# A change to a kernel

A Trainium2 kernel in raw Bass. Each change is traced through the code before it is run; then its result is given, and at the end why.

## The inputs

From the reference program:

~~~python
D_MODEL = 1024
BATCH = 1
SEQ = 1024
DEPTH = 1
N_MEM = 256
MEM_HEADS = 4
MEM_HEAD_DIM = D_MODEL // MEM_HEADS
HEAD_DIM = 64
SWA_HEADS = D_MODEL // HEAD_DIM
SWA_KV_HEADS = 4
WINDOW = 128
BLOCK = 128
REL_BUCKETS = 32
REL_MAX_DIST = 128
CONV_WIDTH = D_MODEL
CONV_K = 3
D_FF = 2816
EPS = 1e-6
NEG_INF = -1e30
POS_PAD = 1 << 30
Q_WIDTH = SWA_HEADS * HEAD_DIM
KV_WIDTH = SWA_KV_HEADS * HEAD_DIM
IN_WIDTHS = (Q_WIDTH, KV_WIDTH, KV_WIDTH, CONV_WIDTH, CONV_WIDTH, CONV_WIDTH, D_MODEL, D_MODEL)
IN_WIDTH = Q_WIDTH + 2 * KV_WIDTH + 3 * CONV_WIDTH + 2 * D_MODEL
kernel_name = "hybrid_gated_swa_shortconv_macaron"
_drawn_inputs = setup_inputs
def setup_inputs(seed: int = 0) -> dict:
    key = jax.random.key(seed)
    ks = jax.random.split(key, 24)
    f32 = jnp.float32
    def dense(k, shape, fan_in):
        return jax.random.normal(k, shape, f32) * (fan_in ** -0.5)
    def gain(k, shape):
        return 1.0 + 0.05 * jax.random.normal(k, shape, f32)
    L = DEPTH
    x = jax.random.normal(ks[0], (BATCH, SEQ, D_MODEL), f32)
    mem = jax.random.normal(ks[1], (BATCH, N_MEM, D_MODEL), f32)
    offsets = jax.random.randint(ks[2], (BATCH, 1), 0, 1024, dtype=jnp.int32)
    positions = offsets + jnp.arange(SEQ, dtype=jnp.int32)[None, :]
    return {
        "x": x,
        "mem": mem,
        "positions": positions,
        "rel_bias": 0.5 * jax.random.normal(ks[3], (REL_BUCKETS, SWA_HEADS), f32),
        "ffn1_norm": gain(ks[4], (L, D_MODEL)),
        "ffn1_w_gu": dense(ks[5], (L, D_MODEL, 2 * D_FF), D_MODEL),
        "ffn1_w_down": dense(ks[6], (L, D_FF, D_MODEL), D_FF),
        "mix_norm": gain(ks[7], (L, D_MODEL)),
        "w_in": dense(ks[8], (L, D_MODEL, IN_WIDTH), D_MODEL),
        "sinks": 0.5 * jax.random.normal(ks[9], (L, SWA_HEADS), f32),
        "conv_w": dense(ks[10], (L, CONV_K, CONV_WIDTH), CONV_K),
        "w_out": dense(ks[11], (L, D_MODEL, D_MODEL), D_MODEL),
        "xattn_norm": gain(ks[12], (L, D_MODEL)),
        "mem_norm": gain(ks[13], (L, D_MODEL)),
        "xattn_wq": dense(ks[14], (L, D_MODEL, D_MODEL), D_MODEL),
        "xattn_wkv": dense(ks[15], (L, D_MODEL, 2 * D_MODEL), D_MODEL),
        "xattn_wo": dense(ks[16], (L, D_MODEL, D_MODEL), D_MODEL),
        "ffn2_norm": gain(ks[17], (L, D_MODEL)),
        "ffn2_w_gu": dense(ks[18], (L, D_MODEL, 2 * D_FF), D_MODEL),
        "ffn2_w_down": dense(ks[19], (L, D_FF, D_MODEL), D_FF),
        "final_norm": gain(ks[20], (D_MODEL,)),
    }
def setup_inputs(seed=0):
    import zlib
    import numpy as np
    out = dict(_drawn_inputs(seed))
    spreads = {}
    factors = {'sinks': 8.0, 'xattn_norm': 8.0, 'mem_norm': 8.0, 'ffn2_norm': 3.254}
    for name, (base, spread) in spreads.items():
        noise = np.random.default_rng([zlib.crc32(name.encode()), seed]).standard_normal(out[name].shape)
        drawn = base * np.exp(spread * noise) if base else spread * noise
        out[name] = __import__('jax').numpy.asarray(drawn.astype(out[name].dtype))
    for name, factor in factors.items():
        out[name] = (out[name] * factor).astype(out[name].dtype)
    return out
~~~

## The kernel

This version passes the check below. Parts that the changes do not touch are left out, as marked.

~~~python
from contextlib import ExitStack
import numpy as np
import concourse.bass as bass
from concourse import mybir
F32, F32R, I32 = mybir.dt.float32, mybir.dt.float32r, mybir.dt.int32
ALU, ACT, AX = mybir.AluOpType, mybir.ActivationFunctionType, mybir.AxisListType
P = 128
D, S, F, M = 1024, 1024, 2816, 256
HALF = 512
DT, FT, NB = D // P, F // P, S // P
HEADS, KVH, HD = 16, 4, 64
MEM_HEADS, MHD = 4, 256
# ... lines 13 to 17 left out
POS_PAD = 1 << 30
POS_HIGH = 1 << 16
POS_ROW = P + S
KV_BLOCKS, FFN_BLOCKS, QKV_BLOCKS, CONV_BLOCKS, Q_BLOCKS, O_BLOCKS = 16, 3 * FT, 12, 48, 8, 8
KV0 = 0
FFN1 = KV0 + KV_BLOCKS
# ... lines 24 to 35 left out
POS_STEPS = 18
def need(eng, sem, n):
    if isinstance(n, int) and n <= 0:
        return
    eng.wait_ge(sem, n + CREDIT)
def stand(eng, passed):
    eng.sem_inc(passed, 1)
def hs(h):
    return slice(h * HALF, (h + 1) * HALF)
def build(nc, xT, memT, weights, gains, conv_w, table, onehot, sinks, positions, out):
    with ExitStack() as ctx:
# ... lines 47 to 68 left out
        qkv = sb("qkv", [P, QKV_BLOCKS, S])
        wsp = sb("wsp", [P, 2, 2, 1024], F32R)
        raw = sb("raw", [P, 2, 1024])
        rstd = sb("rstd", [P, S])
        sq = sb("sq", [P, 2, HALF])
        memh, act, gate, up, bias, sc, vst, mrg, cu, cv, kx, vx, qx, sx, px = overlay(
            [("memh", [P, 2, DT, M], F32R)],
            [("act", [P, 2, S], F32R), ("gate", [P, S], F32), ("up", [P, S], F32)],
            [("bias", [P, 4, HALF], F32),
             ("sc", [P, 4, 2, 258], F32),
             ("vst", [P, 2, P], F32)],
            [("mrg", [P, 2, S], F32R), ("cu", [P, S + 2], F32), ("cv", [P, S], F32)],
            [("kx", [P, 2, 2, M], F32R), ("vx", [P, 2, 2, MHD], F32R), ("qx", [P, 2, 2, 2, 256], F32R),
             ("sx", [P, 2, HALF], F32), ("px", [P, 2, 2, 2, 256], F32R)])
        gn = sb("gn", [P, 6, DT])
        cw = sb("cw", [P, DT, 3])
        ident = sb("ident", [P, P])
        ones = sb("ones", [P, P])
        snk = sb("snk", [P, HEADS])
        tab = sb("tab", [BUCKETS + 1, HEADS])
        epst = sb("epst", [P, 1])
        nmx = sb("nmx", [P, 4, 2])
        rs = sb("rs", [P, 4, 2])
        rden = sb("rden", [P, 4, 2])
# ... lines 93 to 103 stand in the diff
        mem = qkv[:, 4:6, :].rearrange("p a (b m) -> p (a b) m", m=M)
        kvT = qkv[:, 0:4, :].rearrange("p a (b m) -> p (a b) m", m=M)
        vnat = qkv[:, 9:11, :]
        kmem = qkv[:, 8:10, :].rearrange("p a (b m) -> p (a b) m", m=M)
        vmem = qkv[:, 10:12, :]
        cC, cB, cG, cA = (qkv[:, 8 + n, :] for n in range(4))
        acc = x[:, 0:4, :].rearrange("p a (b k) -> p (a b) k", k=2 * P)
        prod = x[:, 4:8, :].rearrange("p a (b k) -> p (a b) k", k=2 * P)
        krow = bias[:, 0, :].rearrange("p (c k) -> p c k", c=2)
        rel, hit = bias[:, 1, 0:2 * P], bias[:, 1, 2 * P:4 * P]
        bkt, one_of = bias[:, 2, 0:2 * P], bias[:, 2, 2 * P:4 * P]
        qcol = bias[:, 3, 0:2]
        trow = sc[:, 0:2, :, :].rearrange("p a h k -> p (a h k)")
        def square(bi, half, k):
            return sq[:, k % 2, :] if bi == 0 else qkv[:, k, hs(half)]
        psA = psum("psA", [P, 2, HALF])
        psB = psum("psB", [P, 2, HALF])
        psD = psum("psD", [P, 4, HALF])
        def psS(n):
            return psA[:, n % 4, :] if n % 4 < 2 else psB[:, n % 4 - 2, :]
        def psQ(n):
            return psA[:, n % 2, :] if n % 4 != 2 else psB[:, 0, :]
        psV = psB[:, 1, 0:P]
        def psT(n):
            return psD[:, n % 2, :]
        def psO(n):
            return psD[:, 2 + n % 2, :]
        bias_dram = nc.dram_tensor("bias_dram", (NB * REGION,), F32)
# ... lines 132 to 134 left out
        pos_dram = nc.dram_tensor("pos_dram", (2 * POS_ROW,), F32)
        const_in = sem("const_in")
        mem_in = sem("mem_in")
        x_in = sem("x_in")
        out_done = sem("out_done")
        tab_in = sem("tab_in")
        vrow_out = sem("vrow_out")
        bias_made = sem("bias_made")
        pos_in = sem("pos_in")
        pos_halves = sem("pos_halves")
        pos_saved = sem("pos_saved")
# ... lines 146 to 155 left out
        vrow_mm, vrow_cp = sem("vrow_mm"), sem("vrow_cp")
# ... lines 157 to 163 left out
        half_done = csem("half_done", "pe")
        d_full = csem("d_full", "pe")
        ss_full = csem("ss_full", "pe")
        a_read, b_read = csem("a_read", "dve"), csem("b_read", "dve")
        x_added = csem("x_added", "dve")
        h_high = csem("h_high", "act")
        h_low = csem("h_low", "dve")
        sq_made = csem("sq_made", "act")
# ... lines 172 to 199 left out
        m_sq, m_ss, m_root, m_rstd = sem("m_sq"), sem("m_ss"), sem("m_root"), sem("m_rstd")
        m_turned, m_copied = sem("m_turned"), sem("m_copied")
# ... lines 202 to 227 left out
        def _(sp):
            def fetch(n, s):
                sp.dma_start(raw[:, s, :], weights[n, :, :] if isinstance(n, int)
                             else weights[bass.ds(n, 1), :, :].rearrange("a p n -> p (a n)")).then_inc(raw_in[s], 16)
# ... lines 232 to 259 left out
        def _(pool):
            credits(pool, "pool")
            pool.memset(ident[:, :], 0.0).then_inc(setup, 1)
            pool.memset(ones[:, :], 1.0).then_inc(setup, 1)
# ... lines 264 to 267 left out
            def split(n, s, i):
# ... lines 269 to 271 left out
                pool.tensor_scalar(wsp[:, s, 0, :], raw[:, s, :], 1.0, 0.0, ALU.mult, ALU.add).then_inc(w_high, 1)
                need(pool, w_high, n + 1)
                pool.tensor_tensor(wsp[:, s, 1, :], raw[:, s, :], wsp[:, s, 0, :].bitcast(F32),
                                   ALU.subtract).then_inc(w_ready, 1)
            def normalise(parts, ring, u):
                need(pool, inverted, u + 1)
                stand(pool, pool_passed)
                for hh, part in enumerate(parts):
                    ins = pool.tensor_scalar(part, part, rden[:, ring, hh:hh + 1], 0.0, ALU.mult, ALU.add)
                ins.then_inc(normed, 1)
# ... lines 282 to 287 left out
            def general_bias(b):
                base = 1 + BLOCK_STEPS * b
                n = 0
                def step(ins):
                    nonlocal n
                    n += 1
                    ins.then_inc(gen, 1)
                    pool.wait_ge(gen, base + n)
                    stand(pool, pool_passed)
                pool.dma_start(krow, bass.AP(pos_dram, b * P, [[0, P], [POS_ROW, 2], [1, 2 * P]])
                               ).then_inc(rows_in, 16)
                with nc.allow_non_contiguous_dma(reason="a position per partition"):
                    pool.dma_start(qcol, bass.AP(pos_dram, P + b * P, [[1, P], [POS_ROW, 2]])).then_inc(rows_in, 16)
# ... lines 301 to 313 left out
                with pool.Fori(0, BUCKETS + 1) as r:
                    at = base + n + 4 * r
                    pool.tensor_scalar(one_of, bkt, 0.0, 1.0, ALU.is_equal, ALU.mult).then_inc(gen, 1)
                    pool.wait_ge(gen, at + 1)
                    stand(pool, pool_passed)
                    pool.tensor_tensor(prod, one_of.rearrange("p (a k) -> p a k", a=1).to_broadcast([P, HEADS, 2 * P]),
                                       trow[:, bass.ds(r * HEADS, HEADS)].rearrange("p (h a) -> p h a", a=1)
                                       .to_broadcast([P, HEADS, 2 * P]), ALU.mult).then_inc(gen, 1)
                    pool.wait_ge(gen, at + 2)
                    pool.tensor_tensor(acc, acc, prod, ALU.add).then_inc(gen, 1)
                    pool.tensor_scalar(bkt, bkt, -1.0, 0.0, ALU.add, ALU.add).then_inc(gen, 1)
# ... lines 325 to 331 left out
            pool.wait_ge(pos_halves, POS_STEPS)
            pool.wait_ge(bias_made, 16 * 6)
            pool.wait_ge(pos_saved, 16 * 4)
# ... lines 335 to 345 left out
            def swa_slot(i, t):
                if r := prepared(i, t, 1):
                    g, b, par, pr = r
# ... lines 349 to 351 left out
                    pool.tensor_tensor(qs[:, 1, 4 * pr:4 * pr + 4, :], qkv[:, 4 * pr:4 * pr + 4, blk],
                                       qs[:, 0, 4 * pr:4 * pr + 4, :].bitcast(F32), ALU.subtract).then_inc(qs_low, 1)
                if r := unit(i, t - 1):
                    u, b, par, j = r
# ... lines 356 to 369 left out
        def _(pe):
# ... lines 371 to 378 left out
            def column(n, s, bank, read, use, first=None):
                need(pe, w_ready, n + 1)
                for half in range(2):
                    need(pe, read, 2 * use + half - 1)
                    for k in range(DT):
                        if first is not None:
                            first(half, k)
                        ins = three(bank[:, half, :], wtile(s, k), [h[:, part, k, hs(half)] for part in range(2)],
                                    k == 0, k == DT - 1)
                    ins.then_inc(half_done, 1)
            def rows(n, s, dn, rhs, ready=None):
                need(pe, w_ready, n + 1)
                for r in range(16):
                    half, m = r // 8, r % 8
                    if ready is not None and m == 0:
                        ready(half)
                    need(pe, x_added, 16 * dn + r - 3)
                    ins = three(psD[:, r % 4, :], wtile(s, m), rhs(half), True, True)
                    ins.then_inc(half_done if m == 7 else d_full, 1)
            def boundary(bi):
# ... lines 399 to 410 stand in the diff
            pe.matmul(psD[0:HEADS, 0, 0:RUN], tab[:, :], hot, start=True, stop=True).then_inc(vrow_mm, 1)
            pe.wait_ge(setup, 4)
            for k in range(DT):
                pe.wait_ge(m_sq, k + 1)
                pe.matmul(psD[:, 1, 0:M], ones[:, :], sq[:, k % 2, 0:M], start=(k == 0), stop=(k == DT - 1)
                          ).then_inc(m_ss, 1)
            pe.wait_ge(m_low, DT)
            def kv_block(n, s, bank, read, use):
                need(pe, w_ready, n + 1)
                need(pe, read, use)
                for k in range(DT):
# ... lines 422 to 439 stand in the diff
                return u - 4
            def ffn(n0, a0, b0, d0, bi):
                def act_rhs(half):
                    return [act[:, part, hs(half)] for part in range(2)]
                def act_ready(t):
                    def wait(half):
                        need(pe, act_low, 2 * t + half + 1)
                    return wait
                t0 = FFN1_T if bi == 0 else FFN2_T
                column(n0, n0, psA, a_read, use_a(a0), first=boundary(bi))
                need(pe, root, 2 * bi + 2)
                column(n0 + 1, n0 + 1, psB, b_read, use_b(b0))
                def body(t, n, s):
                    column(n, s, psA, a_read, use_a(a0) + t)
                    rows(n + 1, s + 1, d0 + t - 1, act_rhs, act_ready(t0 + t - 1))
                    column(n + 2, s, psB, b_read, use_b(b0) + t)
                with pe.Fori(0, (FT - 2) // 2) as i:
                    body(2 * i + 1, n0 + 2 + 6 * i, n0)
# ... lines 458 to 466 stand in the diff
            need(pe, root, 4)
            column(QKV0 + 1, 1, psB, b_read, use_b(QKV_B))
            with pe.Fori(1, QKV_BLOCKS // 2) as i:
                column(QKV0 + 2 * i, 0, psA, a_read, use_a(QKV_A) + i)
                column(QKV0 + 2 * i + 1, 1, psB, b_read, use_b(QKV_B) + i)
            need(pe, a_read, 2 * use_a(CONV_A))
            need(pe, b_read, 2 * use_b(CONV_B))
            need(pe, x_added, 16 * CONV_D)
            def swa_slot(i, t):
                if r := prepared(i, t, 2):
                    g, b, par, pr = r
# ... lines 478 to 480 left out
                if r := unit(i, t + 1):
                    u, b, par, j = r
# ... lines 483 to 489 left out
                if r := unit(i, t - 3):
                    u, b, par, j = r
# ... lines 492 to 496 left out
                    for slot in range(2):
                        ins = three(psO(j)[:, 0:256], [vv[:, part, slot, pr * P:(pr + 1) * P] for part in range(2)],
                                    [pt[:, j % 2, part, slot, :] for part in range(2)], slot == 0, slot == 1)
                    ins.then_inc(pv_done, 1)
                if r := unit(i, t - 1):
                    u, b, par, j = r
                    need(pe, normed, u + 1)
                    need(pe, pt_low, u - 1)
                    for slot in range(2):
                        for hh in range(2):
                            ins = pe.transpose(psT(j)[:, slot * 256 + hh * P:slot * 256 + (hh + 1) * P],
                                               sc[:, j % 4, hh, slot * P:(slot + 1) * P], ident[:, :])
                    ins.then_inc(turned, 1)
# ... lines 510 to 542 left out
            def xattn_head(hd):
                need(pe, x_added, 16 * (O_D + 2 * hd))
                need(pe, kxl, 2 * hd + 2)
                def qk(v):
# ... lines 547 to 549 left out
                    for qb in range(2):
                        for kt in range(2):
                            ins = three(psS(v)[:, qb * 256:(qb + 1) * 256],
                                        [qx[:, v % 2, part, kt, qb * P:(qb + 1) * P] for part in range(2)],
                                        [kx[:, part, kt, :] for part in range(2)], kt == 0, kt == 1)
                    ins.then_inc(qk_done, 1)
                def turn(v):
# ... lines 557 to 559 left out
                    for mt in range(2):
                        for qb in range(2):
                            ins = pe.transpose(psT(v)[:, mt * 256 + qb * P:mt * 256 + (qb + 1) * P],
                                               sx[:, v % 2, qb * 256 + mt * P:qb * 256 + (mt + 1) * P], ident[:, :])
                    ins.then_inc(turned, 1)
                def pv(v):
# ... lines 566 to 568 left out
                    for dt in range(2):
                        for mt in range(2):
                            ins = three(psO(v)[:, dt * 256:(dt + 1) * 256],
                                        [vx[:, part, mt, dt * P:(dt + 1) * P] for part in range(2)],
                                        [px[:, v % 2, part, mt, :] for part in range(2)], mt == 0, mt == 1)
                    ins.then_inc(pv_done, 1)
# ... lines 575 to 583 left out
                for kk in range(2):
                    rows(O0 + 2 * hd + kk, kk, O_D + 2 * hd + kk, lambda half: [
                        h[:, part, bass.ds(2 * hd + kk, 1), hs(half)].rearrange("p a s -> p (a s)")
                        for part in range(2)])
            with pe.Fori(0, MEM_HEADS) as hd:
                xattn_head(hd)
            ffn(FFN2, FFN2_A, FFN2_B, FFN2_D, 3)
            need(pe, b_read, 2 * (use_b(FFN2_B) + FT))
            for half in range(2):
                for k in range(DT):
                    squares(4, half, k)
        @block.scalar
        def _(act_e):
            e = act_e
            credits(e, "act")
# ... lines 599 to 609 stand in the diff
                e.activation(memh[:, 0, k, :], mem[:, k, :], ACT.Copy, scale=gn[:, 4, k:k + 1]).then_inc(m_high, 1)
                if k >= 2:
                    e.wait_ge(m_ss, k - 1)
                e.activation(sq[:, k % 2, 0:M], mem[:, k, :], ACT.Square).then_inc(m_sq, 1)
            e.wait_ge(m_ss, DT)
            e.wait_ge(vec_setup, 2)
            e.activation(rstd[:, 0:M], psD[:, 1, 0:M], ACT.Sqrt, bias=epst[:, 0:1], scale=1.0 / D).then_inc(m_root, 1)
            def bias_by_distance():
                e.wait_ge(vrow_cp, 1)
                e.dma_start(bass.AP(vrow_dram, 0, [[RUN, HEADS], [1, RUN]]), vrow).then_inc(vrow_out, 16)
            def bias_shifted():
                e.wait_ge(vrow_out, 16)
                e.dma_start(bass.AP(bias_dram, REGION, [[ROWLEN + 1, P], [1, ROWLEN]]),
                            bass.AP(vrow_dram, 0, [[0, P], [1, ROWLEN]])).then_inc(bias_made, 16)
                e.wait_ge(setup, 4)
                for q in range(4):
                    e.dma_start(region(0, 0, P, P + q * 4 * RUN, [[RUN, 4], [1, P]]),
                                negt.rearrange("p (a k) -> p a k", a=1).to_broadcast([P, 4, P])
                                ).then_inc(bias_made, 16)
            def bias_block0():
# ... lines 630 to 670 stand in the diff
                        need(e, a_read, 2 * (a0 - 4 + t) + half + 1)
                        e.activation(gate[:, hs(half)], gate[:, hs(half)], ACT.Silu).then_inc(silu_done, 1)
                    for half in range(2):
                        need(e, act_mid, 2 * (t0 + t) + half + 1)
# ... lines 675 to 680 stand in the diff
            e.dma_start(x_dram[:, :, :], x[:, :, :]).then_inc(x_saved, 16)
            e.wait_ge(x_saved, 16)
            need(e, h_low, 32)
            e.wait_ge(tables_done, 1)
            need(e, a_read, 2 * 32)
            need(e, b_read, 2 * 32)
            def swa_slot(i, t):
                if r := prepared(i, t, 3):
                    g, b, par, pr = r
                    need(e, v_turned, g + 1)
                    need(e, pv_done, 4 * g - 4)
                    e.activation(vv[:, 0, par, pr * P:(pr + 1) * P], psV, ACT.Copy).then_inc(vv_high, 1)
                if r := unit(i, t):
                    u, b, par, j = r
                    need(e, maxed, u + 1)
                    for hh in range(2):
                        part = sc[:, j % 4, hh, 0:2 * P + 1]
                        ins = e.activation(part, part, ACT.Exp, bias=nmx[:, j % 4, hh:hh + 1],
                                           accum_out=rs[:, j % 4, hh:hh + 1])
                    ins.then_inc(exp_done, 1)
                if r := prepared(i, t, 0):
                    g, b, par, pr = r
                    blk = bass.ds(b * P, P)
                    need(e, qk_done, 4 * g - 4)
                    stand(e, act_passed)
                    e.activation(qs[:, 0, 4 * pr:4 * pr + 4, :], qkv[:, 4 * pr:4 * pr + 4, blk], ACT.Copy
                                 ).then_inc(qs_high, 1)
                    for kh in range(2):
                        own = slice(kh * HD, (kh + 1) * HD)
                        e.activation(kz[own, 0, pr, kh, par, :], qkv[own, 8 + pr, blk], ACT.Copy).then_inc(kz_high, 1)
                    need(e, v_turned, g - 1)
                    stand(e, act_passed)
                    e.activation(vst[:, pr, :], qkv[:, 10 + pr, blk], ACT.Copy).then_inc(vst_made, 1)
                if r := unit(i, t - 2):
                    u, b, par, j = r
# ... lines 716 to 719 left out
                if r := unit(i, t - 4):
                    u, b, par, j = r
                    need(e, pv_done, u + 1)
                    stand(e, act_passed)
                    for hh in range(2):
                        ins = e.activation(qkv[hh * HD:(hh + 1) * HD, j, bass.ds(b * P, P)],
                                           psO(j)[hh * HD:(hh + 1) * HD, hh * P:(hh + 1) * P], ACT.Copy)
                    ins.then_inc(o_out, 1)
# ... lines 728 to 730 left out
            def conv_tile(t):
# ... lines 732 to 737 left out
                for half in range(2):
                    need(e, b_read, 2 * (CONV_B - 4 + 2 * t + 1) + half + 1)
                    e.activation(cG[:, hs(half)], cG[:, hs(half)], ACT.Sigmoid).then_inc(conv_s, 1)
                for half in range(2):
                    need(e, a_read, 2 * (CONV_A - 4 + 3 * t + 2) + half + 1)
                    e.activation(cA[:, hs(half)], cA[:, hs(half)], ACT.Sigmoid).then_inc(conv_s, 1)
                for half in range(2):
                    need(e, act_mid, 2 * (CONV_T + t) + half + 1)
                    e.activation(mrg[:, 0, hs(half)], cB[:, hs(half)], ACT.Copy).then_inc(act_high, 1)
# ... lines 747 to 749 left out
            e.dma_start(qkv[:, 8:12, :], kv_dram[:, :, :]).then_inc(kv_back, 16)
# ... lines 751 to 754 left out
            def xattn_head(hd):
                need(e, qk_done, 64 + 4 * hd)
                stand(e, act_passed)
                e.activation(kx[:, 0, :, :], kmem[:, bass.ds(2 * hd, 2), :], ACT.Copy).then_inc(kxs, 1)
                need(e, pv_done, 64 + 4 * hd)
                stand(e, act_passed)
                e.activation(vx[:, 0, :, :], vmem[:, :, bass.ds(hd * MHD, MHD)], ACT.Copy).then_inc(kxs, 1)
                def queries(v):
                    need(e, qk_done, 64 + 4 * hd + v - 1)
                    stand(e, act_passed)
                    e.activation(qx[:, v % 2, 0, :, :], qkv[:, bass.ds(2 * hd, 2), v * 256:(v + 1) * 256], ACT.Copy,
                                 scale=MHD ** -0.5).then_inc(qs_high, 1)
                def exps(v):
# ... lines 768 to 770 left out
                    for qb in range(2):
                        part = sx[:, v % 2, qb * 256:(qb + 1) * 256]
                        ins = e.activation(part, psS(v)[:, qb * 256:(qb + 1) * 256], ACT.Exp,
                                           bias=nmx[:, v, qb:qb + 1], accum_out=rs[:, v, qb:qb + 1])
                    ins.then_inc(exp_done, 1)
                def high(v):
                    u = 64 + 4 * hd + v
                    need(e, turned, u + 1)
                    need(e, pv_done, u - 1)
                    e.activation(px[:, v % 2, 0, :, :].rearrange("p s k -> p (s k)"), psT(v), ACT.Copy
                                 ).then_inc(pt_high, 1)
                def outp(v):
                    need(e, pv_done, 64 + 4 * hd + v + 1)
                    stand(e, act_passed)
                    e.activation(h[:, 0, bass.ds(2 * hd, 2), v * 256:(v + 1) * 256],
                                 psO(v).rearrange("p (d q) -> p d q", d=2), ACT.Copy).then_inc(xo_high, 1)
                queries(0)
                queries(1)
                for v in range(6):
# ... lines 790 to 793 left out
                    if 0 <= v - 1 < 4:
                        high(v - 1)
                    if 0 <= v - 2 < 4:
                        outp(v - 2)
            with e.Fori(0, MEM_HEADS) as hd:
# ... lines 799 to 802 left out
            for half in range(2):
                for k in range(0, DT, 4):
                    e.wait_ge(outs, 8 * half + k + 4)
                    e.dma_start(out[:, k:k + 4, hs(half)], qkv[:, k:k + 4, hs(half)]).then_inc(out_done, 16)
            e.wait_ge(out_done, 16 * 4)
        @block.vector
        def _(v_e):
            e = v_e
            credits(e, "dve")
            e.memset(tab[BUCKETS:BUCKETS + 1, :], NEG_INF).then_inc(vec_setup, 1)
            e.memset(epst[:, :], EPS).then_inc(vec_setup, 1)
            e.wait_ge(vrow_mm, 1)
            e.tensor_copy(vrow, psD[0:HEADS, 0, 0:RUN]).then_inc(vrow_cp, 1)
            e.wait_ge(const_in, 48)
            for k in range(DT):
                e.wait_ge(m_high, k + 1)
# ... lines 819 to 865 stand in the diff
                e.scalar_tensor_tensor(out=h[:, 1, k, hs(half)], in0=x[:, k, hs(half)], scalar=gn[:, gain, k:k + 1],
                                       in1=h[:, 0, k, hs(half)].bitcast(F32), op0=ALU.mult, op1=ALU.subtract
                                       ).then_inc(h_low, 1)
            def rstds(bi):
                for half in range(2):
                    need(e, root, 2 * bi + half + 1)
                    e.reciprocal(rstd[:, hs(half)], rstd[:, hs(half)]).then_inc(rstd_made, 1)
                need(e, rstd_made, 2 * bi + 2)
            def add(n, dn, r, scale):
                half, m = r // 8, r % 8
                if m == 7:
                    need(e, half_done, 2 * n + half + 1)
                else:
                    need(e, d_full, 14 * dn + 7 * half + m + 1)
                need(e, x_added, 16 * dn + r - 15)
                e.scalar_tensor_tensor(out=x[:, m, hs(half)], in0=psD[:, r % 4, :], scalar=scale,
                                       in1=x[:, m, hs(half)], op0=ALU.mult, op1=ALU.add).then_inc(x_added, 1)
            def boundary(bi, n, dn, scale, gain):
                for r in range(17):
                    if r < 16:
                        add(n, dn, r, scale)
# ... lines 887 to 897 stand in the diff
                    n = n0 + 3 * t - 1 if not isinstance(t, int) else n0
                    for half in range(2):
                        need(e, half_done, 2 * n + half + 1)
                        e.tensor_tensor(gate[:, hs(half)], psA[:, half, :], rstd[:, hs(half)], ALU.mult
                                        ).then_inc(a_read, 1)
                def ups(t):
                    for half in range(2):
                        need(e, half_done, 2 * (n0 + 3 * t + 1) + half + 1)
                        e.tensor_tensor(up[:, hs(half)], psB[:, half, :], rstd[:, hs(half)], ALU.mult
                                        ).then_inc(b_read, 1)
                        need(e, b_read, b1 + 2 * t + half + 1)
                        need(e, silu_done, 2 * (s0 + t) + half + 1)
                        e.tensor_tensor(up[:, hs(half)], up[:, hs(half)], gate[:, hs(half)], ALU.mult
                                        ).then_inc(act_mid, 1)
                    for half in range(2):
                        need(e, act_high, 2 * (t0 + t) + half + 1)
                        need(e, act_mid, 2 * (t0 + t) + half + 1)
                        e.tensor_tensor(act[:, 1, hs(half)], up[:, hs(half)], act[:, 0, hs(half)].bitcast(F32),
# ... lines 916 to 921 stand in the diff
                        add(n0 + 3 * t, dn0 + t - 1, r, 0.5)
                    ups(t)
            ffn(FFN1, 0, FFN1_T, FFN1_D)
            boundary(1, QKV0 - 1, FFN1_D + FT - 1, 0.5, 1)
            def project(i, n0, scale=None):
                for par, (bank, read) in enumerate(((psA, a_read), (psB, b_read))):
                    for half in range(2):
                        need(e, half_done, 2 * (n0 + 2 * i + par) + half + 1)
                        dst = qkv[:, bass.ds(2 * i + par, 1), hs(half)].rearrange("p a s -> p (a s)")
                        if scale is None:
                            e.tensor_tensor(dst, bank[:, half, :], rstd[:, hs(half)], ALU.mult).then_inc(read, 1)
                        else:
# ... lines 934 to 939 stand in the diff
            with e.Fori(DT // 2, QKV_BLOCKS // 2) as i:
                project(i, QKV0)
            need(e, a_read, 2 * 32)
            need(e, b_read, 2 * 32)
            e.wait_ge(x_saved, 16)
            e.wait_ge(tables_done, 1)
            for g in range(2):
                e.memset(kz[g * HD:(g + 1) * HD, :, :, 1 - g, :, :].bitcast(F32), 0.0).then_inc(vec_setup, 1)
# ... lines 948 to 950 left out
            def swa_slot(i, t):
                if r := unit(i, t):
                    u, b, par, j = r
# ... lines 954 to 958 left out
                    e.tensor_tensor(sc[:, j % 4, :, 0:2 * P], psQ(j).rearrange("p (h k) -> p h k", h=2),
                                    bias[:, j % 4, :].rearrange("p (h k) -> p h k", h=2), ALU.add).then_inc(scored, 1)
                if r := unit(i, t - 1):
                    u, b, par, j = r
                    need(e, exp_done, u + 1)
                    e.reciprocal(rden[:, j % 4, :], rs[:, j % 4, :]).then_inc(inverted, 1)
                if r := unit(i, t):
                    u, b, par, j = r
# ... lines 967 to 970 left out
                if r := prepared(i, t, 1):
                    g, b, par, pr = r
                    for kh in range(2):
                        own = slice(kh * HD, (kh + 1) * HD)
                        need(e, kz_high, 2 * g + kh + 1)
                        e.tensor_tensor(kz[own, 1, pr, kh, par, :], qkv[own, 8 + pr, bass.ds(b * P, P)],
                                        kz[own, 0, pr, kh, par, :].bitcast(F32), ALU.subtract).then_inc(kz_low, 1)
                if r := prepared(i, t - 1, 3):
                    g, b, par, pr = r
                    need(e, vv_high, g + 1)
                    e.tensor_tensor(vv[:, 1, par, pr * P:(pr + 1) * P], psV,
                                    vv[:, 0, par, pr * P:(pr + 1) * P].bitcast(F32), ALU.subtract).then_inc(vv_low, 1)
                if r := unit(i, t - 3):
                    u, b, par, j = r
# ... lines 985 to 993 left out
            def conv_tile(t, peeled):
# ... lines 995 to 998 left out
                def scaled(dst, bank, read, n):
                    for half in range(2):
                        need(e, half_done, 2 * n + half + 1)
                        e.tensor_tensor(dst[:, hs(half)], bank[:, half, :], rstd[:, hs(half)], ALU.mult
                                        ).then_inc(read, 1)
# ... lines 1004 to 1006 left out
                for half in range(2):
                    need(e, b_read, 2 * B + half + 1)
                    seg = cu[:, 2 + half * HALF:2 + (half + 1) * HALF]
                    e.tensor_tensor(seg, seg, cC[:, hs(half)], ALU.mult).then_inc(conv_v, 1)
# ... lines 1011 to 1014 left out
                for tap in (1, 2):
                    for half in range(2):
# ... lines 1017 to 1021 left out
                        e.scalar_tensor_tensor(out=cv[:, hs(half)], in0=cu[:, tap + half * HALF:tap + (half + 1) * HALF],
                                               scalar=cwt[:, :, tap:tap + 1].rearrange("p a b -> p (a b)"),
                                               in1=cv[:, hs(half)], op0=ALU.mult, op1=ALU.add).then_inc(conv_v, 1)
                scaled(cB, psA, a_read, n + k)
                need(e, a_read, 2 * (A + 1) + 2)
                for half in range(2):
                    need(e, conv_v, v + 4 + half + 1)
                    e.tensor_tensor(cB[:, hs(half)], cB[:, hs(half)], cv[:, hs(half)], ALU.mult).then_inc(conv_v, 1)
                scaled(cG, psB, b_read, n + k + 1)
                for half in range(2):
                    need(e, conv_s, 6 * t + 2 + half + 1)
                    need(e, conv_v, v + 6 + half + 1)
                    e.tensor_tensor(cB[:, hs(half)], cB[:, hs(half)], cG[:, hs(half)], ALU.mult).then_inc(conv_v, 1)
                scaled(cA, psA, a_read, n + k + 2)
                att = qkv[:, t, :] if isinstance(t, int) else qkv[:, bass.ds(t, 1), :].rearrange("p a s -> p (a s)")
                for half in range(2):
                    need(e, conv_s, 6 * t + 4 + half + 1)
                    e.tensor_tensor(cA[:, hs(half)], cA[:, hs(half)], att[:, hs(half)], ALU.mult).then_inc(conv_v, 1)
                for half in range(2):
                    need(e, conv_v, v + 10 + half + 1)
                    e.tensor_tensor(cB[:, hs(half)], cB[:, hs(half)], cA[:, hs(half)], ALU.add).then_inc(act_mid, 1)
                for half in range(2):
# ... lines 1044 to 1046 left out
                    e.tensor_tensor(mrg[:, 1, hs(half)], cB[:, hs(half)], mrg[:, 0, hs(half)].bitcast(F32),
                                    ALU.subtract).then_inc(act_low, 1)
# ... lines 1049 to 1056 left out
            def xattn_head(hd, last):
                need(e, kxs, 2 * hd + 1)
                e.tensor_tensor(kx[:, 1, :, :], kmem[:, bass.ds(2 * hd, 2), :], kx[:, 0, :, :].bitcast(F32),
                                ALU.subtract).then_inc(kxl, 1)
                need(e, kxs, 2 * hd + 2)
                e.tensor_tensor(vx[:, 1, :, :], vmem[:, :, bass.ds(hd * MHD, MHD)], vx[:, 0, :, :].bitcast(F32),
                                ALU.subtract).then_inc(kxl, 1)
                def queries(v):
                    need(e, qs_high, 2 * NB + 4 * hd + v + 1)
                    e.scalar_tensor_tensor(out=qx[:, v % 2, 1, :, :],
                                           in0=qkv[:, bass.ds(2 * hd, 2), v * 256:(v + 1) * 256],
                                           scalar=MHD ** -0.5, in1=qx[:, v % 2, 0, :, :].bitcast(F32),
                                           op0=ALU.mult, op1=ALU.subtract).then_inc(xq_low, 1)
# ... lines 1070 to 1084 left out
                def outp(v):
                    need(e, xo_high, 4 * hd + v + 1)
                    dst = h[:, :, bass.ds(2 * hd, 2), v * 256:(v + 1) * 256]
                    e.tensor_tensor(dst[:, 1, :, :], psO(v).rearrange("p (d q) -> p d q", d=2),
                                    dst[:, 0, :, :].bitcast(F32), ALU.subtract).then_inc(xo_low, 1)
# ... lines 1090 to 1111 left out
            for half in range(2):
                for k in range(DT):
                    e.scalar_tensor_tensor(out=qkv[:, k, hs(half)], in0=x[:, k, hs(half)],
                                           scalar=gn[:, 5, k:k + 1], in1=rstd[:, hs(half)],
                                           op0=ALU.mult, op1=ALU.mult).then_inc(outs, 1)
# ... lines 1117 to 1154 left out
        "xT": tiles(x[0].T), "memT": tiles(mem[0].T), "weights": np.concatenate(blocks, 0), "gains": gains,
# ... lines 1156 to 1175 left out
~~~

## The check

Each version is built for the chip and then run in the instruction-level simulator with its race detector on. The run must end, and the outputs must be finite and agree with the reference within bounds. A version can fail by a data race, a semaphore race, a deadlock, NaN or inf, wrong values, a read of memory that it has not written, or a refusal by the build. The simulator fills memory that was never written with NaN and refuses most reads of bytes that still belong to an earlier tile.

## Change 1, to the kernel above

~~~diff
--- before.py
+++ after.py
@@ -93,11 +93,10 @@
         hot = qkv[0:BUCKETS + 1, 6, 0:RUN]
         vrow = qkv[0:HEADS, 7, 0:RUN]
         negt = qkv[:, 8, 0:P]
-        ipos = qkv[0:1, 2, :].bitcast(I32)
-        ihalf = qkv[0:1, 3:5, :].bitcast(I32)
-        fpos = (qkv[0:1, 6, :], qkv[0:1, 11, :])
+        ipos = qkv[0:1, 5, :].bitcast(I32)
+        work = (qkv[0:1, 4, :], qkv[0:1, 11, :])
+        fpos = (qkv[0:1, 6, :], qkv[0:1, 7, :])
         fpad = (qkv[0:1, 8, P:2 * P], qkv[0:1, 8, 2 * P:3 * P])
-        fdiff = qkv[0:1, 3:5, 0:S - 1]
         odd = sb("odd", [1, 4])
         steps = sb("steps", [1, NB])
         flags = sb("flags", [1, 1 + NB], I32)
@@ -399,12 +398,13 @@
                 def first(half, k):
                     r = 16 * bi + 8 * half + k
                     need(pe, h_low, r + 1)
-                    squares(bi, half, k)
+                    if bi > 0:
+                        squares(bi, half, k)
                 return first
             def squares(bi, half, k):
                 r = 16 * bi + 8 * half + k
                 need(pe, sq_made, r + 1)
-                pe.matmul(psB[:, half, :], ones[:, :], square(bi, half, k), start=(k == 0), stop=(k == DT - 1)
+                pe.matmul((psD if bi == 0 else psB)[:, half, :], ones[:, :], square(bi, half, k), start=(k == 0), stop=(k == DT - 1)
                           ).then_inc(ss_full, 1)
             pe.wait_ge(tab_in, 32)
             pe.wait_ge(vec_setup, 1)
@@ -422,18 +422,25 @@
                     ins = three(bank[:, 0, 0:M], wtile(s, k), [memh[:, part, k, :] for part in range(2)],
                                 k == 0, k == DT - 1)
                 ins.then_inc(half_done, 2)
-            with pe.Fori(0, KV_BLOCKS // 2) as i:
-                kv_block(2 * i, 0, psA, a_read, i)
-                kv_block(2 * i + 1, 1, psB, b_read, i)
-            need(pe, a_read, 8)
-            need(pe, b_read, 8)
-            for t in range(DT):
+            def turn_values(t):
+                need(pe, (a_read, b_read)[t % 2], (DT + t) // 2 + 1)
                 for mt in range(2):
                     n = 2 * t + mt
                     if n >= 2:
                         pe.wait_ge(m_copied, n - 1)
                     pe.transpose(psD[:, 2 + n % 2, 0:P], kvT[:, DT + t, mt * P:(mt + 1) * P], ident[:, :]
                                  ).then_inc(m_turned, 1)
+            for n in range(KV_BLOCKS):
+                kv_block(n, n % 2, (psA, psB)[n % 2], (a_read, b_read)[n % 2], n // 2)
+                if n == 0:
+                    pe.wait_ge(vrow_cp, 1)
+                if n == DT:
+                    pe.wait_ge(m_root, 1)
+                squares(0, n // DT, n % DT)
+                if n >= DT + 2:
+                    turn_values(n - DT - 2)
+            turn_values(DT - 2)
+            turn_values(DT - 1)
             def use_a(u):
                 return u - 4
             def use_b(u):
@@ -458,9 +465,9 @@
                     body(2 * i + 2, n0 + 5 + 6 * i, n0 + 1)
                 body(FT - 1, n0 + 2 + 3 * (FT - 2), n0)
                 rows(n0 + 3 * FT - 1, n0 + 1, d0 + FT - 1, act_rhs, act_ready(t0 + FT - 1))
-            pe.wait_ge(m_root, 1)
+            need(pe, a_read, 8)
+            need(pe, b_read, 8)
             pe.wait_ge(m_copied, 16)
-            pe.wait_ge(vrow_cp, 1)
             ffn(FFN1, FFN1_A, FFN1_B, FFN1_D, 0)
             need(pe, b_read, 2 * use_b(QKV_B))
             column(QKV0, 0, psA, a_read, use_a(QKV_A), first=boundary(1))
@@ -599,11 +606,10 @@
             e.dma_start(gn[:, :, :], gains).then_inc(const_in, 16)
             e.dma_start(mem, memT).then_inc(mem_in, 16)
             e.dma_start(tab[0:BUCKETS, :], table).then_inc(tab_in, 16)
-            e.dma_start(ipos, positions).then_inc(pos_in, 16)
             e.dma_start(hot, onehot).then_inc(tab_in, 16)
-            e.dma_start(x[:, :, :], xT).then_inc(x_in, 16)
             e.dma_start(cw[:, :, :], conv_w).then_inc(const_in, 16)
             e.dma_start(snk[:, :], bass.AP(sinks.tensor, 0, [[0, P], [1, HEADS]])).then_inc(const_in, 16)
+            e.dma_start(x[:, :, :], xT).then_inc(x_in, 16)
             e.wait_ge(const_in, 48)
             e.wait_ge(mem_in, 16)
             for k in range(DT):
@@ -630,41 +636,44 @@
                 e.wait_ge(bias_made, 16 * 5)
                 e.dma_start(region(0, 0, P, 2 * P, [[RUN, HEADS], [1, P]]),
                             region(1, 0, P, 2 * P, [[RUN, HEADS], [1, P]])).then_inc(bias_made, 16)
-            def tile_out(bi, half, k, gain):
-                r = 16 * bi + 8 * half + k
-                if gain is not None:
-                    e.activation(h[:, 0, k, hs(half)], x[:, k, hs(half)], ACT.Copy,
-                                 scale=gn[:, gain, k:k + 1]).then_inc(h_high, 1)
+            def high(bi, half, k, gain):
+                e.activation(h[:, 0, k, hs(half)], x[:, k, hs(half)], ACT.Copy,
+                             scale=gn[:, gain, k:k + 1]).then_inc(h_high, 1)
+            def squares(bi, half, k):
                 if bi == 0:
-                    need(e, ss_full, r - 1)
+                    need(e, ss_full, 8 * half + k - 1)
                 e.activation(square(bi, half, k), x[:, k, hs(half)], ACT.Square).then_inc(sq_made, 1)
             def roots(bi):
                 for half in range(2):
                     need(e, ss_full, 16 * bi + 8 * (half + 1))
-                    e.activation(rstd[:, hs(half)], psB[:, half, :], ACT.Sqrt, bias=epst[:, 0:1],
+                    e.activation(rstd[:, hs(half)], (psD if bi == 0 else psB)[:, half, :], ACT.Sqrt, bias=epst[:, 0:1],
                                  scale=1.0 / D).then_inc(root, 1)
             def boundary(bi, dn, gain):
                 for half in range(2):
                     for k in range(DT):
                         if dn is not None:
                             need(e, x_added, 16 * dn + 8 * half + k + 1)
-                        tile_out(bi, half, k, gain)
+                        if gain is not None:
+                            high(bi, half, k, gain)
+                        squares(bi, half, k)
                 roots(bi)
+            bias_by_distance()
             e.wait_ge(x_in, 16)
+            for half in range(2):
+                for k in range(DT):
+                    high(0, half, k, 0)
+            bias_shifted()
             e.wait_ge(m_ss, DT)
             for half in range(2):
                 for k in range(DT):
-                    tile_out(0, half, k, 0)
+                    squares(0, half, k)
+            need(e, a_read, 8)
+            need(e, b_read, 8)
+            roots(0)
             e.wait_ge(m_copied, 16)
             e.dma_start(kv_dram[:, 0:2, :], qkv[:, 0:2, :]).then_inc(kv_saved, 16)
             e.dma_start(kv_dram[:, 2:4, :], vnat).then_inc(kv_saved, 16)
-            e.wait_ge(pos_halves, POS_STEPS)
-            for c in range(2):
-                e.dma_start(bass.AP(pos_dram, c * POS_ROW, [[P, 1], [1, P]]), fpad[c]).then_inc(pos_saved, 16)
-                e.dma_start(bass.AP(pos_dram, c * POS_ROW + P, [[S, 1], [1, S]]), fpos[c]).then_inc(pos_saved, 16)
-            bias_by_distance()
-            roots(0)
-            bias_shifted()
+            e.dma_start(ipos, positions).then_inc(pos_in, 16)
             def ffn(s0, a0, t0):
                 with e.Fori(0, FT) as t:
                     for half in range(2):
@@ -675,6 +684,10 @@
                         e.activation(act[:, 0, hs(half)], up[:, hs(half)], ACT.Copy).then_inc(act_high, 1)
             ffn(0, FFN1_A, FFN1_T)
             bias_block0()
+            e.wait_ge(pos_halves, POS_STEPS)
+            for c in range(2):
+                e.dma_start(bass.AP(pos_dram, c * POS_ROW, [[P, 1], [1, P]]), fpad[c]).then_inc(pos_saved, 16)
+                e.dma_start(bass.AP(pos_dram, c * POS_ROW + P, [[S, 1], [1, S]]), fpos[c]).then_inc(pos_saved, 16)
             e.wait_ge(kv_saved, 32)
             boundary(1, FFN1_D + FT - 1, 1)
             need(e, x_added, 16 * CONV_D)
@@ -819,47 +832,9 @@
                 e.scalar_tensor_tensor(out=memh[:, 1, k, :], in0=mem[:, k, :], scalar=gn[:, 4, k:k + 1],
                                        in1=memh[:, 0, k, :].bitcast(F32), op0=ALU.mult, op1=ALU.subtract
                                        ).then_inc(m_low, 1)
-            steps_done = 0
-            def step(ins):
-                nonlocal steps_done
-                steps_done += 1
-                ins.then_inc(pos_halves, 1)
-                e.wait_ge(pos_halves, steps_done)
-            e.wait_ge(pos_in, 16)
-            for b in range(NB):
-                ins = e.memset(steps[:, b:b + 1], float(b - 1))
-            step(ins)
-            step(e.memset(fpad[0], float(POS_PAD // POS_HIGH)))
-            step(e.memset(fpad[1], 0.0))
-            step(e.tensor_scalar(ihalf[:, 0, :], ipos, 16, None, ALU.arith_shift_right))
-            step(e.tensor_scalar(ihalf[:, 1, :], ipos, POS_HIGH - 1, None, ALU.bitwise_and))
-            for c in range(2):
-                step(e.tensor_copy(fpos[c], ihalf[:, c, :]))
-            for c in range(2):
-                step(e.tensor_tensor(fdiff[:, c, :], fpos[c][:, 1:], fpos[c][:, 0:S - 1], ALU.subtract))
-            step(e.scalar_tensor_tensor(out=fdiff[:, 0, :], in0=fdiff[:, 0, :], scalar=float(POS_HIGH),
-                                        in1=fdiff[:, 1, :], op0=ALU.mult, op1=ALU.add))
-            step(e.tensor_scalar(fdiff[:, 0, :], fdiff[:, 0, :], 1.0, None, ALU.not_equal))
-            step(e.tensor_reduce(odd[:, 0:1], fdiff[:, 0, :], AX.X, ALU.max))
-            step(e.tensor_scalar(odd[:, 1:2], fpos[0][:, 0:1], float(POS_PAD // POS_HIGH - 1), None, ALU.is_ge))
-            step(e.tensor_scalar(odd[:, 2:3], fpos[0][:, 0:1], float(POS_PAD // POS_HIGH), None, ALU.is_le))
-            step(e.tensor_tensor(odd[:, 1:2], odd[:, 1:2], odd[:, 2:3], ALU.mult))
-            step(e.tensor_tensor(odd[:, 0:1], odd[:, 0:1], odd[:, 1:2], ALU.max))
-            step(e.tensor_copy(flags[:, 0:1], odd[:, 0:1]))
-            step(e.tensor_scalar(flags[:, 1:], steps[:, :], odd[:, 0:1], 1.0, ALU.mult, ALU.add))
             e.wait_ge(m_root, 1)
             e.reciprocal(rstd[:, 0:M], rstd[:, 0:M]).then_inc(m_rstd, 1)
             e.wait_ge(m_rstd, 1)
-            with e.Fori(0, KV_BLOCKS // 2) as i:
-                for par, (bank, read) in enumerate(((psA, a_read), (psB, b_read))):
-                    need(e, half_done, 2 * (2 * i + par) + 2)
-                    e.tensor_tensor(kvT[:, bass.ds(2 * i + par, 1), :].rearrange("p a m -> p (a m)"),
-                                    bank[:, 0, 0:M], rstd[:, 0:M], ALU.mult).then_inc(read, 1)
-            for t in range(DT):
-                for mt in range(2):
-                    n = 2 * t + mt
-                    e.wait_ge(m_turned, n + 1)
-                    e.tensor_copy(vnat[:, mt, t * P:(t + 1) * P], psD[:, 2 + n % 2, 0:P]).then_inc(m_copied, 1)
             def low(bi, half, k, gain):
                 r = 16 * bi + 8 * half + k
                 need(e, h_high, r + 1)
@@ -887,11 +862,53 @@
                     if r >= 1 and gain is not None:
                         low(bi, (r - 1) // 8, (r - 1) % 8, gain)
                 rstds(bi)
-            e.wait_ge(x_in, 16)
-            for half in range(2):
-                for k in range(DT):
-                    low(0, half, k, 0)
+            def copy_values(t):
+                for mt in range(2):
+                    n = 2 * t + mt
+                    e.wait_ge(m_turned, n + 1)
+                    e.tensor_copy(vnat[:, mt, t * P:(t + 1) * P], psD[:, 2 + n % 2, 0:P]).then_inc(m_copied, 1)
+            for n in range(KV_BLOCKS):
+                bank, read = ((psA, a_read), (psB, b_read))[n % 2]
+                need(e, half_done, 2 * n + 2)
+                e.tensor_tensor(kvT[:, n, :], bank[:, 0, 0:M], rstd[:, 0:M], ALU.mult).then_inc(read, 1)
+                if n == 0:
+                    e.wait_ge(x_in, 16)
+                low(0, n // DT, n % DT, 0)
+                if n >= DT + 2:
+                    copy_values(n - DT - 2)
+            copy_values(DT - 2)
+            copy_values(DT - 1)
             rstds(0)
+            def look_at_positions():
+                steps_done = 0
+                e.wait_ge(pos_in, 16)
+                e.wait_ge(vrow_out, 16)
+                def step(ins):
+                    nonlocal steps_done
+                    steps_done += 1
+                    ins.then_inc(pos_halves, 1)
+                    e.wait_ge(pos_halves, steps_done)
+                for b in range(NB):
+                    ins = e.memset(steps[:, b:b + 1], float(b - 1))
+                step(ins)
+                step(e.memset(fpad[0], float(POS_PAD // POS_HIGH)))
+                step(e.memset(fpad[1], 0.0))
+                step(e.tensor_scalar(work[0].bitcast(I32), ipos, 16, None, ALU.arith_shift_right))
+                step(e.tensor_scalar(work[1].bitcast(I32), ipos, POS_HIGH - 1, None, ALU.bitwise_and))
+                for c in range(2):
+                    step(e.tensor_copy(fpos[c], work[c].bitcast(I32)))
+                for c in range(2):
+                    step(e.tensor_tensor(work[c][:, 1:], fpos[c][:, 1:], fpos[c][:, 0:S - 1], ALU.subtract))
+                step(e.scalar_tensor_tensor(out=work[0][:, 1:], in0=work[0][:, 1:], scalar=float(POS_HIGH),
+                                            in1=work[1][:, 1:], op0=ALU.mult, op1=ALU.add))
+                step(e.tensor_scalar(work[0][:, 1:], work[0][:, 1:], 1.0, None, ALU.not_equal))
+                step(e.tensor_reduce(odd[:, 0:1], work[0][:, 1:], AX.X, ALU.max))
+                step(e.tensor_scalar(odd[:, 1:2], fpos[0][:, 0:1], float(POS_PAD // POS_HIGH - 1), None, ALU.is_ge))
+                step(e.tensor_scalar(odd[:, 2:3], fpos[0][:, 0:1], float(POS_PAD // POS_HIGH), None, ALU.is_le))
+                step(e.tensor_tensor(odd[:, 1:2], odd[:, 1:2], odd[:, 2:3], ALU.mult))
+                step(e.tensor_tensor(odd[:, 0:1], odd[:, 0:1], odd[:, 1:2], ALU.max))
+                step(e.tensor_copy(flags[:, 0:1], odd[:, 0:1]))
+                step(e.tensor_scalar(flags[:, 1:], steps[:, :], odd[:, 0:1], 1.0, ALU.mult, ALU.add))
             def ffn(n0, s0, t0, dn0):
                 b1 = 2 * ((FFN1_B if n0 == FFN1 else FFN2_B) - 4)
                 def gates(t):
@@ -916,6 +933,8 @@
                                         ALU.subtract).then_inc(act_low, 1)
                 gates(0)
                 ups(0)
+                if n0 == FFN1:
+                    look_at_positions()
                 with e.Fori(1, FT) as t:
                     gates(t)
                     for r in range(16):
@@ -934,6 +953,7 @@
                             e.scalar_tensor_tensor(out=dst, in0=bank[:, half, :], scalar=scale,
                                                    in1=rstd[:, hs(half)], op0=ALU.mult, op1=ALU.mult).then_inc(read, 1)
             e.wait_ge(kv_saved, 32)
+            e.wait_ge(pos_saved, 16 * 4)
             e.wait_ge(bias_made, 16 * 6)
             with e.Fori(0, DT // 2) as i:
                 project(i, QKV0, HD ** -0.5)
~~~

### Trace

1. The hunks, in order.
 - Views: `ipos` moves to `qkv` plane 5, `work` takes planes 4 and 11, `fpos` planes 6 and 7; `fpad` stays in plane 8.
 - PE `boundary`/`squares`: for block 0 the sum of squares goes to `psD` banks 0 and 1, outside `first`.
 - PE KV loop: unrolled to 16 trips, with `squares(0, ...)` and `turn_values` mixed in.
 - PE before FFN1: `a_read`/`b_read` 8 stay, while the `m_root` and `vrow_cp` waits move into the loop.
 - ACT loads: `ipos` load goes late, `xT` load after the constants.
 - ACT prologue: `high`, `squares` and `roots(0)` are rearranged; the four `pos_saved` DMAs move behind `bias_block0()`.
 - DVE: KV scaling unrolled with `low` and `copy_values`; the position work becomes `look_at_positions()`, after FFN1's `ups(0)`.
 - DVE before `project`: a `pos_saved` wait of 64 is added.

2. Is `psD` bank 0 free at the first new square? The table matmul wrote `psD[0:HEADS, 0, 0:RUN]` and DVE copies it out, raising `vrow_cp`. At n = 0 PE runs `pe.wait_ge(vrow_cp, 1)` before `squares(0, 0, 0)`. Bank 1 held the memory sum of squares, which ACT reads under `m_root`; PE waits for that at n = 8, before half 1 starts. Trips 0..7 touch bank 0 only, and 8..15 bank 1. Each has `start` at k = 0 and `stop` at k = 7. Turns use banks 2 and 3. The banks are disjoint.

3. Does FFN1 overwrite `psD` before ACT has read it? `rows` begins with `x_added` thresholds of -3..0 and so has no early wait. But `ffn` executes `need(pe, root, 2)` before the second column, and both `roots(0)` reads precede those increments. Banks 2 and 3 are covered by `m_copied` 16. Closed.

4. `rstd` holds the memory scale while DVE drains KV tiles. ACT's `need(e, a_read, 8)` and `need(e, b_read, 8)` stand before `roots(0)`, and eight tiles per bank is the whole KV loop. DVE reciprocates later on `root`. `sq` passes from memory to block 0 behind `m_ss` 8; square k then waits for `ss_full` 8*half+k-1, so a two-slot ring holds.

5. Can the unrolled loops lock? `kv_block(n)` needs n//2 reads: 0 at n = 0, 5 at n = 10, 7 at n = 15. At n = 10, `turn_values(0)` needs `a_read` (8+0)//2+1 = 5, given by tile 8. `copy_values(0)` sits in DVE trip 10, after tile 10's scaling, which needs only PE's `kv_block(10)`. At n = 15, `turn_values(5)` reads tile 13 and needs `b_read` 7, given at n = 13. The tail turns t = 6, 7 need 8 and 8. For the second turn of t = 5, n = 11 waits `m_copied` 10; all of t = 4's copies give 10. ACT reaches `squares` after `bias_shifted`, whose inputs `vrow_out` and `setup` do not depend on KV. All sixteen `high` calls precede them and need only `x_in`. There is no cycle in the printed lines.

6. Do the new position views have free bytes at first write? `ipos` plane 5 was `mem`. Its DMA follows `m_copied` 16, which DVE raises after all its `mem` reads; ACT's own reads are covered by `m_ss` and `m_high` followed by DVE's progress. Plane 4 is the same. `hot` in plane 6 was read by the matmul behind `vrow_mm`. `vrow` in plane 7 is read by the DMA behind `vrow_out`, and `look_at_positions` waits `vrow_out` 16. `vnat` occupies planes 9 and 10, so plane 11 is free. `fpad` at P:3P misses `negt` at 0:P. The step count is 1+2+2+2+2+1+1+1+1+1+1+1+1+1 = 18, equal to `POS_STEPS`. Each dependent step waits for the previous one. In `work`, element 0 is excluded by the `1:` slices, matching the S-1 differences.

7. Does delaying the positions lock Pool? Pool waits `bias_made` 96 beside `pos_saved` 64. The last `bias_made` increment comes from `bias_block0()`, already behind ACT's FFN1 loop, so in passing code those waits cannot precede FFN1's splits. Delaying `pos_saved` to just after the same point adds no cycle.

8. Who reuses planes 6 and 7 after the `fpos` DMAs? ACT now executes `bias_block0()`, waits `pos_halves`, issues four DMAs with `fpad[c]` and `fpos[c]` as source and `pos_saved` as completion, waits `kv_saved` 32, then calls `boundary(1, ...)`. There `square(1, half, k)` is `qkv[:, k, hs(half)]`. At half 0, k = 6, ACT writes plane 6 columns 0..511 on all partitions, partition 0 included; k = 7 writes plane 7; half 1 writes the other columns. These are exactly the bytes that the DMAs read.

9. Does any wait put those DMA reads before the squares? `kv_saved` belongs to two earlier DMAs. `need(e, x_added, 16*dn+8*half+k+1)` concerns DVE additions, whose chain goes through `act_high`, PE rows and FFN1 weights; none waits on `pos_saved`. Pool's wait is, by step 7, later than FFN1's splits and so not in that chain. DVE's added `e.wait_ge(pos_saved, 16 * 4)` stands after its `boundary(1, ...)` and protects only `project`. ACT has no `pos_saved` wait, and program order after issuing a DMA says nothing about its completion.

10. Was that equally open before? Formerly the four DMAs preceded `bias_by_distance()` on the same queue, and ACT then waited `vrow_out`. The Trainium skill's DMA page states that, within one queue of one SDMA engine, an earlier descriptor has finished reading when a later one completes. That gave the old reads a later waited DMA behind them. Now nothing issued behind the position DMAs is waited on before the squares. The old protection is gone with the move.

11. Forecast. Bank reuse, counts, values and the unrolled loops hold. The remaining fault is a write after read: ACT's block-1 squares into planes 6 and 7 against the `pos_saved` DMAs from `fpos`, with no ordering. In time the DMA may well be done before k = 6, so values may survive. A detector working from ordering reports a data race there.

Verdict before the run: it fails with a data race (chance of passing: 22 in 100).

### Result

The version failed with a data race.

~~~text
RaceCondition: Single-core race (core 0)
WRITE(qkv) without proper synchronization with prior op READ(qkv) that updates pos_saved to 32, but this WRITE only waited on pos_saved >= 0. The prior op is SDMA packets on HWDGE queue of Activation (qActDynamicHW) engines 0 (#18 on engine 0).
Prior Instruction I-6113 : ACT DMACopy out=[dt.float32@pos_dram_set+128:[[1024, 1], [1, 1024]]] in=[dt.float32@qkv_set+6144:[[12288, 1], [1, 1024]]] queue=qActDynamicHW mode=Copy oob_is_err=True cce_op=AluOpType.bypass single_packet=False ant_dge_precooked=True  update:S[pos_saved]+=16
Current Instruction I-6137 : ACT Activation out=[dt.float32@qkv_set+6144:[[12288, 128], [1, 512]]] in=[dt.float32@x_set+6144:[[8192, 128], [1, 512]], 0, 1, 0] func=ActivationFunctionType.Square  update:S[sq_made]++1
~~~

## Trying a fix

Step 9 already found this. `pos_saved` 32 belongs to the read I-6113, the DMA of `fpos[0]` (plane 6, offset 6144); I-6137 is ACT's `square(1, 0, 6)` and waited for 0. Step 8's plane 7 has the same gap. ACT needs the full count of 64 before `boundary(1, ...)`, since all four DMAs share the semaphore.

~~~diff
--- before.py
+++ after.py
@@ -690,4 +690,5 @@
                 e.dma_start(bass.AP(pos_dram, c * POS_ROW + P, [[S, 1], [1, S]]), fpos[c]).then_inc(pos_saved, 16)
             e.wait_ge(kv_saved, 32)
+            e.wait_ge(pos_saved, 16 * 4)
             boundary(1, FFN1_D + FT - 1, 1)
             need(e, x_added, 16 * CONV_D)
~~~

The wait for 64 stands on ACT after the four DMAs and before the first block-1 square, so both reads of `fpos` have completed before planes 6 and 7 are written. It cannot lock: the DMAs need only `pos_halves` 18, which DVE reaches before its FFN1 loop. No count or space changes. What remains is a second fault that the first one hid, perhaps in the rearranged KV prologue or in Pool's later waits. Chance of passing: 86 in 100.

The patched version passed the check.

The run confirms that ACT's wait for 64 closes the race and locks nothing; the patched version was not run on a chip. It cures the fault. It gives up overlap of the position DMAs with block 1's `high` copies and its squares up to k = 5. "the DMAs need only `pos_halves` 18" is too narrow: they also stand behind ACT's FFN1 loop and `bias_block0()`. A wait for 64 just before block 1's square at half 0, k = 6, the first to write plane 6, would also put the reads before the writes; that placement was not run.

## Why change 1 failed

The rule, from the Trainium skill's DMA page: only the full increment shows that a DMA is done, and issuing it from an engine does not hold that engine's later instructions until it is done. Before the change a DMA of `bias_by_distance()` followed on the same queue and ACT waited for `vrow_out`; that likely covered the reads, since within one ring a later packet's write comes after an earlier packet's read. A chip could store squares as positions if the DMA lagged; not run.

The trace in hindsight. Steps 8 and 9 decided it, and they hold. Recounted: 18 position steps; `a_read` 5 for `turn_values(0)`, `b_read` 7 for `turn_values(5)`, `m_copied` 10 before n = 11; four DMAs bring `pos_saved` to 64. The pass of the patched version, which adds only one wait, settles in the simulator the doubts closed in steps 2 to 7 over `psD`, `rstd`, the unrolled loops, the new planes and Pool's later wait. Step 10's account of the old protection is inference from the skill page; no run isolates it. No second fault showed.

To carry over. When DMAs that read a scratch buffer are moved later on an issuing engine, list the next writer of every plane they read and check that this writer is ordered behind their full completion count, or behind that of a later DMA of the same queue that uses the same SDMA engines, by its own wait or by a semaphore from an engine that has waited for it. A wait on another engine that the writer does not follow protects nothing. On an HWDGE queue, such as ACT's here, a later waited DMA vouches only for the reads on the SDMA engines that it uses itself, since the DMA page says that completion there is not FIFO per issuing engine.
